# MLP pass: seven-product block schedule, DMA-accumulated low parts for some first-layer weights, reordered second-layer products and gate chunks

A Trainium2 kernel in Tile, reviewed for correctness before it was run.

## The reference

~~~python
import jax, jax.numpy as jnp
from jax import lax
import numpy as np
D_MODEL = 2048
BATCH = 1
SEQ = 256
DEPTH = 2
EPS = 1e-6
N_EVEN = (DEPTH + 1) // 2
N_ODD = DEPTH // 2
D_CONV = D_MODEL // 2
D_POOL = D_MODEL - D_CONV
CONV_WIDTH = 31
POOL_WINDOWS = (2, 4, 8, 16)
POOL_GROUPS = len(POOL_WINDOWS)
POOL_GROUP_DIM = D_POOL // POOL_GROUPS
D_IN = 2 * D_CONV + D_POOL
FOURIER_GROUPS = 8
FOURIER_GROUP_DIM = D_MODEL // FOURIER_GROUPS
D_FF = 4 * D_MODEL
PLE_DIM = 256
kernel_name = "hybrid_conv_pool_fourier_encoder"
def rms_norm(x, g):
    x32 = x.astype(jnp.float32)
    y = x32 * lax.rsqrt(jnp.mean(x32 * x32, axis=-1, keepdims=True) + EPS)
    return (y * g.astype(jnp.float32)).astype(x.dtype)
def layer_norm(x, g, b):
    x32 = x.astype(jnp.float32)
    mu = jnp.mean(x32, axis=-1, keepdims=True)
    xc = x32 - mu
    y = xc * lax.rsqrt(jnp.mean(xc * xc, axis=-1, keepdims=True) + EPS)
    return (y * g.astype(jnp.float32) + b.astype(jnp.float32)).astype(x.dtype)
def conformer_conv(u, conv_w, conv_b, ln_g, ln_b):
    a, gate = jnp.split(u, 2, axis=-1)
    v = a * jax.nn.sigmoid(gate)
    half = CONV_WIDTH // 2
    v = lax.conv_general_dilated(
        v, conv_w[:, None, :], window_strides=(1,), padding=[(half, half)],
        dimension_numbers=("NWC", "WIO", "NWC"), feature_group_count=D_CONV) + conv_b
    return jax.nn.silu(layer_norm(v, ln_g, ln_b))
def multiscale_pool(u, pool_w, pool_scale):
    b, s, _ = u.shape
    ug = u.reshape(b, s, POOL_GROUPS, POOL_GROUP_DIM)
    ug32 = ug.astype(jnp.float32)
    cs = jnp.concatenate([jnp.zeros((b, 1, POOL_GROUPS, POOL_GROUP_DIM), jnp.float32),
                          jnp.cumsum(ug32, axis=1)], axis=1)
    t = np.arange(s)
    means = []
    for gi, win in enumerate(POOL_WINDOWS):
        lo = np.clip(t - win // 2, 0, s - 1)
        hi = np.clip(t + win // 2 - 1, 0, s - 1) + 1
        cnt = (hi - lo).astype(np.float32)[None, :, None]
        csg = cs[:, :, gi]
        means.append((csg[:, hi] - csg[:, lo]) / cnt)
    mixed = (jnp.stack(means, axis=2) - ug32).astype(u.dtype)
    y = jnp.einsum("bsgc,gcd->bsgd", mixed, pool_w).reshape(b, s, D_POOL)
    return y * pool_scale
def fourier_mix(h):
    b, s, d = h.shape
    hg = h.reshape(b, s, FOURIER_GROUPS, FOURIER_GROUP_DIM).astype(jnp.float32)
    f = jnp.fft.fftn(hg, axes=(1, 3), norm="ortho").real
    return f.reshape(b, s, d).astype(h.dtype)
def setup_inputs(seed: int = 0) -> dict:
    key = jax.random.key(seed)
    ks = iter(jax.random.split(key, 32))
    def w(shape, fan_in):
        return jax.random.normal(next(ks), shape, jnp.float32) * (fan_in ** -0.5)
    def gain(shape):
        return 1.0 + 0.1 * jax.random.normal(next(ks), shape, jnp.float32)
    def small(shape):
        return 0.02 * jax.random.normal(next(ks), shape, jnp.float32)
    return {
        "x": jax.random.normal(next(ks), (BATCH, SEQ, D_MODEL), jnp.float32),
        "p": jax.random.normal(next(ks), (DEPTH, BATCH, SEQ, PLE_DIM), jnp.float32),
        "ev_norm": gain((N_EVEN, D_MODEL)),
        "ev_w_in": w((N_EVEN, D_MODEL, D_IN), D_MODEL),
        "ev_conv_w": w((N_EVEN, CONV_WIDTH, D_CONV), CONV_WIDTH),
        "ev_conv_b": small((N_EVEN, D_CONV)),
        "ev_ln_g": gain((N_EVEN, D_CONV)),
        "ev_ln_b": small((N_EVEN, D_CONV)),
        "ev_pool_w": w((N_EVEN, POOL_GROUPS, POOL_GROUP_DIM, POOL_GROUP_DIM), POOL_GROUP_DIM),
        "ev_pool_scale": gain((N_EVEN, D_POOL)),
        "ev_w_out": w((N_EVEN, D_CONV + D_POOL, D_MODEL), D_CONV + D_POOL),
        "od_norm": gain((N_ODD, D_MODEL)),
        "od_w_out": w((N_ODD, D_MODEL, D_MODEL), D_MODEL),
        "mlp_norm": gain((DEPTH, D_MODEL)),
        "mlp_w1": w((DEPTH, D_MODEL, D_FF), D_MODEL),
        "mlp_w2": w((DEPTH, D_FF, D_MODEL), D_FF),
        "ple_norm": gain((DEPTH, D_MODEL)),
        "ple_w_gate": w((DEPTH, D_MODEL, D_MODEL), D_MODEL),
        "ple_w_proj": w((DEPTH, PLE_DIM, D_MODEL), PLE_DIM),
        "final_norm": gain((D_MODEL,)),
    }
def reference(x, p, ev_norm, ev_w_in, ev_conv_w, ev_conv_b, ev_ln_g, ev_ln_b,
              ev_pool_w, ev_pool_scale, ev_w_out, od_norm, od_w_out,
              mlp_norm, mlp_w1, mlp_w2, ple_norm, ple_w_gate, ple_w_proj, final_norm):
    for i in range(DEPTH):
        j = i // 2
        if i % 2 == 0:
            h = rms_norm(x, ev_norm[j])
            u = h @ ev_w_in[j]
            y_conv = conformer_conv(u[..., :2 * D_CONV], ev_conv_w[j], ev_conv_b[j],
                                    ev_ln_g[j], ev_ln_b[j])
            y_pool = multiscale_pool(u[..., 2 * D_CONV:], ev_pool_w[j], ev_pool_scale[j])
            x = x + jnp.concatenate([y_conv, y_pool], axis=-1) @ ev_w_out[j]
        else:
            h = rms_norm(x, od_norm[j])
            x = x + fourier_mix(h) @ od_w_out[j]
        h = rms_norm(x, mlp_norm[i])
        x = x + jnp.square(jax.nn.relu(h @ mlp_w1[i])) @ mlp_w2[i]
        g = jax.nn.sigmoid(rms_norm(x, ple_norm[i]) @ ple_w_gate[i])
        x = x + g * (p[i] @ ple_w_proj[i])
    return rms_norm(x, final_norm)
_drawn_inputs = setup_inputs
def setup_inputs(seed=0):
    import zlib
    import numpy as np
    out = dict(_drawn_inputs(seed))
    spreads = {}
    factors = {'ev_conv_b': 4.056, 'ev_ln_b': 7.707, 'ple_norm': 3.903}
    for name, (base, spread) in spreads.items():
        noise = np.random.default_rng([zlib.crc32(name.encode()), seed]).standard_normal(out[name].shape)
        drawn = base * np.exp(spread * noise) if base else spread * noise
        out[name] = __import__('jax').numpy.asarray(drawn.astype(out[name].dtype))
    for name, factor in factors.items():
        out[name] = (out[name] * factor).astype(out[name].dtype)
    return out
~~~

## The kernel before

This version passed the check below.

~~~python
import math
from contextlib import ExitStack
import numpy as np
import concourse.bass as bass
import concourse.tile as tile
from concourse import mybir
from concourse.masks import make_identity
from concourse._compat import with_exitstack
F32 = mybir.dt.float32
F32R = mybir.dt.float32r
I32 = mybir.dt.int32
AF = mybir.ActivationFunctionType
ALU = mybir.AluOpType
AX = mybir.AxisListType
P = 128
D = 2048
S = 256
DC = 1024
FF = 8192
TAPS = 31
HALF = 15
EPS = 1e-6
LAYERS = 2
PAD = S + 2 * HALF
SE = S + 2
PRIO = 400
RAW_BUFS = 4
RSQRT_MAGIC = float(0x5F3759DF)
R_EV, R_MLP, R_PLE, R_OD, R_CB, R_LG, R_LB, R_PS = 0, 16, 48, 80, 96, 104, 112, 120
PASSES_W_MOVES = ((0, 0), (0, 1), (1, 0))
PASSES_W_STAYS = ((0, 0), (0, 1), (1, 0))
class Weights:
    def __init__(self, nc, raw_pool, hl_pool, split_ahead, load_ahead):
        self.nc, self.raw_pool, self.hl_pool = nc, raw_pool, hl_pool
        self.split_ahead, self.load_ahead = split_ahead, load_ahead
        self.srcs, self.todo, self.raw, self.ready, self.last = [], [], {}, {}, {}
        self.loaded = self.split = self.used = 0
        self.hold = 10 ** 6
    def source(self, src, cols=2048, pieces=1):
        self.srcs.append((src, cols, pieces))
        return len(self.srcs) - 1
    def made(self, steps, lo="vector"):
        for step in steps:
            for r in (step[1][0], step[2][0]) if step[0] == "add" else (step[1][0],):
                self.last[r] = len(self.todo)
        self.todo.append((steps, lo))
    def add(self, src, cols=2048, pieces=1, lo="vector"):
        r, w = self.source(src, cols, pieces), cols // pieces
        self.made([("split", (r, i * w), i * w, w) for i in range(pieces)], lo)
    def add_seven(self, tiles):
        q, parts = 1024, []
        for x, y in tiles:
            x, y = self.source(x), self.source(y)
            parts += [
                [("split", (x, 0))], [("split", (x, q))],
                [("add", (x, 0), (y, 0)), ("split", (y, q))], [("split", (x, 0))],
                [("add", (y, 0), (y, q)), ("split", (y, 0))], [("add", (x, 0), (y, q)), ("split", (x, 0))],
                [("add", (x, 0), (x, q)), ("split", (x, 0))]]
        for k in range(0, len(parts), 2):
            self.made([step + ((i * q, q) if step[0] == "split" else (q,))
                       for i, part in enumerate(parts[k:k + 2]) for step in part])
    def load(self, after_first=None):
        src, cols, pieces = self.srcs[self.loaded]
        t = self.raw_pool.tile([P, 2048], F32, tag="raw", name=f"raw{self.loaded}")
        w = cols // pieces
        for i in range(pieces):
            self.nc.sync.dma_start(out=t[:, i * w:(i + 1) * w], in_=src[:, i * w:(i + 1) * w])
            if i == 0 and after_first:
                after_first()
        self.raw[self.loaded] = t
        self.loaded += 1
    def divide(self, after_first=None):
        n = self.split
        steps, lo = self.todo[n]
        hl = self.hl_pool.tile([P, 2, 2048], F32R, tag="hl", name=f"hl{n}")
        for i, (what, (r, c), other, w) in enumerate(steps):
            src = self.raw[r][:, c:c + w]
            if what == "add":
                self.nc.vector.tensor_tensor(src, src, self.raw[other[0]][:, other[1]:other[1] + w], ALU.add)
                continue
            to = slice(other, other + w)
            self.nc.scalar.activation(hl[:, 0, to], src, AF.Copy)
            getattr(self.nc, lo).tensor_tensor(hl[:, 1, to], src, hl[:, 0, to].bitcast(F32), ALU.subtract)
            if i == 0 and after_first:
                after_first()
        for r in [r for r in self.raw if self.last[r] == n]:
            del self.raw[r]
        self.ready[n] = hl
        self.split += 1
    def sources_of(self, n):
        return max(r for step in self.todo[n][0] for r in ((step[1][0], step[2][0]) if step[0] == "add" else (step[1][0],))) + 1
    def run_ahead(self):
        to_split = min(len(self.todo), self.used + 1 + self.split_ahead, self.hold)
        to_load = self.sources_of(min(len(self.todo), self.used + 1 + self.split_ahead + self.load_ahead) - 1)
        more = True
        while more:
            more = False
            if self.loaded < to_load and len(self.raw) < RAW_BUFS:
                self.load()
                more = True
            if self.split < to_split and self.loaded >= self.sources_of(self.split):
                self.divide()
                more = True
    def next(self):
        self.run_ahead()
        self.used += 1
        return self.ready.pop(self.used - 1)
@with_exitstack
def encoder(ctx: ExitStack, tc: tile.TileContext, a, out: bass.AP):
    nc = tc.nc
    const = ctx.enter_context(tc.tile_pool(name="const", bufs=1))
    raw_pool = ctx.enter_context(tc.tile_pool(name="raw_pool", bufs=RAW_BUFS))
    hl_pool = ctx.enter_context(tc.tile_pool(name="hl_pool", bufs=4))
    act_pool = ctx.enter_context(tc.tile_pool(name="act_pool", bufs=10))
    work = ctx.enter_context(tc.tile_pool(name="work", bufs=2))
    small = ctx.enter_context(tc.tile_pool(name="small", bufs=2))
    mm_pool = ctx.enter_context(tc.tile_pool(name="mm_pool", bufs=3, space=bass.MemoryType.PSUM))
    sm_pool = ctx.enter_context(tc.tile_pool(name="sm_pool", bufs=2, space=bass.MemoryType.PSUM))
    ws = Weights(nc, raw_pool, hl_pool, 3, 2)
    def add_in(j):
        for c in range(4):
            ws.add(a["w_in"][j, c], pieces=4 if j == 0 else 1, lo="vector" if j < 1 or j == 1 and c < 2 else "gpsimd")
    def add_out(n, cs, lo):
        for c in cs:
            ws.add(a["ev_w_out"][n, c], lo=lo)
    for j in (0, 1, 2, 4, 3):
        add_in(j)
    ws.add(a["pool_mean"][0], cols=1024, lo="gpsimd")
    add_in(5)
    ws.add(a["pool_w"][0], cols=1024, lo="gpsimd")
    ws.add(a["pool_mean"][1], cols=1024, lo="gpsimd")
    add_out(0, (2,), "gpsimd")
    ws.add(a["pool_w"][1], cols=1024, lo="gpsimd")
    add_out(2, (2, 3), "gpsimd")
    add_out(0, (3,), "gpsimd")
    add_out(1, (2, 3), "gpsimd")
    add_out(3, (2, 3), "vector")
    for n, c in ((0, 0), (1, 0), (0, 1), (1, 1), (2, 0), (2, 1), (3, 0), (3, 1)):
        add_out(n, (c,), "vector")
    def add_mlp(i):
        def w1(q):
            for c in range(4):
                ws.add(a["mlp_w1"][i, q, c])
        def w2(f, n):
            for q in (2 * f, 2 * f + 1):
                ws.add(a["mlp_w2"][i, n, q])
        def pair(f):
            ws.add_seven([(a["mlp_w2"][i, 0, q], a["mlp_w2"][i, 1, q]) for q in (2 * f, 2 * f + 1)])
        w1(0)
        w1(1)
        for f in range(8):
            if f < 7:
                w1(2 * f + 2)
            w2(f, 2)
            pair(f)
            if f < 7:
                w1(2 * f + 3)
            w2(f, 3)
    def add_ple(i):
        for n in range(4):
            parts = [(a["ple_w_gate"][i, n, c], 2048) for c in range(4)]
            parts.insert(0 if i == LAYERS - 1 and n == 3 else 4, (a["ple_w_proj"][i, n], 1024))
            for src, cols in parts:
                ws.add(src, cols=cols)
    add_mlp(0)
    add_ple(0)
    ws.add(a["dft"], cols=512 + 4 * SE)
    for n in range(4):
        for c in range(4):
            ws.add(a["od_w_out"][n, c])
    add_mlp(1)
    add_ple(1)
    x = const.tile([P, 2, D], F32, name="x")
    vT = const.tile([P, P + 8 * TAPS], F32, name="vT")
    cwT = vT[:, P:].rearrange("p (c k) -> p c k", c=8)
    warm = small.tile([P, 1], F32, name="warm", tag="warm", bufs=1)
    nc.gpsimd.memset(warm, 0.0)
    nc.scalar.activation(warm, warm, AF.Sigmoid)
    nc.sync.dma_start(out=vT, in_=a["vecs"])
    x_in = [act_pool.tile([P, 4, S], F32, tag="act", name=f"x_in{c}") for c in range(4)]
    def load_x(c, k):
        nc.sync.dma_start(out=x_in[c][:, k], in_=a["xT"][c, :, k])
    load_x(0, slice(0, 2))
    ws.load(lambda: load_x(0, slice(2, 4)))
    for c in range(1, 4):
        load_x(c, slice(0, 4))
        if c < 3:
            ws.load()
    ident = const.tile([P, P], F32, name="ident")
    make_identity(nc, ident)
    ones = const.tile([P, P], F32, name="ones")
    nc.gpsimd.memset(ones, 1.0 / DC)
    rows = const.tile([P, S], F32, name="rows")
    sums = const.tile([P, 4 * 512], F32, name="sums")
    later = []
    def in_order():
        return tc.manual_schedule(engines={mybir.EngineType.Activation, mybir.EngineType.DVE})
    def put_off(f, steps=4):
        later.append([steps, f])
    def tick():
        for entry in later[:]:
            entry[0] -= 1
            if entry[0] <= 0:
                later.remove(entry)
                entry[1]()
    def act_tile(name):
        return act_pool.tile([P, 2, 4, S], F32R, tag="act", name=name)
    def divide_psum(dst, src, scale):
        hi, lo = dst
        nc.scalar.activation(hi, src, AF.Identity if scale is not None else AF.Copy,
                             scale=1.0 if scale is None else scale)
        if scale is None:
            nc.vector.tensor_tensor(lo, src, hi.bitcast(F32), ALU.subtract)
        else:
            nc.vector.scalar_tensor_tensor(lo, src, scale, hi.bitcast(F32), ALU.mult, ALU.subtract)
    def rsqrt(y, v, scale, shape, pool, tags):
        m = pool.tile(shape, F32, name="rs_m", tag=tags[0])
        nc.vector.tensor_scalar(m, v, scale, EPS, ALU.mult, ALU.add)
        nc.vector.tensor_single_scalar(y.bitcast(I32), m.bitcast(I32), 1, ALU.logical_shift_right)
        nc.vector.tensor_scalar(y.bitcast(I32), y.bitcast(I32), -1.0, RSQRT_MAGIC, ALU.mult, ALU.add)
        for _ in range(3):
            q = pool.tile(shape, F32, name="rs_q", tag=tags[1])
            nc.vector.scalar_tensor_tensor(q, y, -0.5, y, ALU.mult, ALU.mult)
            nc.vector.tensor_tensor(q, q, m, ALU.mult)
            nc.vector.scalar_tensor_tensor(y, q, 1.5, y, ALU.add, ALU.mult)
    class Norm:
        def __init__(self, name, row, parts=4):
            self.name, self.row = name, row
            self.ssq = small.tile([P, 2, parts], F32, name=f"ssq_{name}", tag="ssq")
            if parts > 4:
                nc.vector.memset(self.ssq, 0.0)
            self.rstd = small.tile([P, 2], F32, name=f"rstd_{name}", tag="rstd")
            self.xT = [None] * 4
        def squares(self, c, ts=(0, 1), cols=slice(0, 512), at=None):
            at = c if at is None else at
            for t in ts:
                junk = work.tile([P, 512], mybir.dt.bfloat16, name="junk", tag="junk", bufs=1)
                nc.scalar.activation(junk[:, cols], x[:, t, c * 512 + cols.start:c * 512 + cols.stop], AF.Square,
                                     accum_out=self.ssq[:, t, at:at + 1])
        def finish(self, ts=slice(0, 2)):
            n = ts.stop - ts.start
            tot = small.tile([P, n], F32, name=f"tot_{self.name}", tag="tot")
            nc.vector.tensor_reduce(tot, self.ssq[:, ts], AX.X, ALU.add)
            rsqrt(self.rstd[:, ts], tot, 1.0 / D, [P, n], small, ("rm", "rq"))
        def scale(self, c, src, hs=(0, 1)):
            if hs[0] == 0:
                self.xT[c] = act_tile(f"xT_{self.name}_{c}")
            xt = self.xT[c]
            for h in hs:
                s = src(h)
                for j in range(2):
                    k = self.row + 4 * c + 2 * h + j
                    divide_psum((xt[:, 0, 2 * h + j], xt[:, 1, 2 * h + j]), s[:, j], vT[:, k:k + 1])
        def chunk(self, c):
            def turned(h):
                tr = sm_pool.tile([P, 2, S], F32, tag="sm", name=f"tr_{self.name}_{c}{h}")
                for j in range(2):
                    k = 4 * c + 2 * h + j
                    for t in range(2):
                        nc.tensor.transpose(tr[:, j, t * P:(t + 1) * P], x[:, t, k * P:(k + 1) * P], ident)
                return tr
            self.squares(c)
            put_off(lambda: self.scale(c, turned))
            if c == 3:
                self.finish()
    def psum_mm(name):
        return mm_pool.tile([P, 1024], F32, tag="mm", name=name)
    def halved(ps):
        return [ps[:, :512], ps[:, 512:]]
    def rows_product(ps, acts, kts, first, last, w=None, ts=(0, 1), cols=slice(0, 512)):
        w = ws.next() if w is None else w
        if not isinstance(ps, list):
            ps = halved(ps)
        for kt in kts:
            for t in ts:
                for i, (s, m) in enumerate(PASSES_W_MOVES):
                    nc.tensor.matmul(ps[t][:, cols],
                                     lhsT=acts[:, s, kt, t * P:(t + 1) * P],
                                     rhs=w[:, m, kt * 512 + cols.start:kt * 512 + cols.stop],
                                     start=first and kt == kts[0] and i == 0,
                                     stop=last and kt == kts[-1] and i == 2)
            tick()
    def cols_product(out_ps, pairs, bank_first):
        n = len(pairs) * 3
        i = 0
        for w, act in pairs:
            for sw, sa in PASSES_W_STAYS:
                nc.tensor.matmul(out_ps, lhsT=w[sw], rhs=act[sa], start=bank_first and i == 0,
                                 stop=i == n - 1, skip_group_check=True)
                i += 1
    def add_to_x(ps, n, scale=None):
        for t in range(2):
            xs = x[:, t, n * 512:(n + 1) * 512]
            if scale is None:
                nc.vector.tensor_tensor(xs, ps[:, t * 512:(t + 1) * 512], xs, ALU.add)
            else:
                nc.vector.scalar_tensor_tensor(xs, ps[:, t * 512:(t + 1) * 512], scale[:, t:t + 1], xs,
                                               ALU.mult, ALU.add)
    def halves(tile_, *idx):
        return tuple(tile_[(slice(None), h) + idx] for h in range(2))
    norm = Norm("ev", R_EV)
    with in_order():
        for c in range(4):
            def x_part(h):
                return x_in[c][:, 2 * h:2 * h + 2]
            if c == 0:
                norm.scale(c, x_part, (0,))
                ws.divide(lambda: norm.scale(c, x_part, (1,)))
            else:
                norm.scale(c, x_part)
                if c == 3:
                    ws.load()
                ws.divide()
            nc.scalar.activation(x_in[c], x_in[c], AF.Square)
            if c:
                nc.vector.tensor_tensor(x_in[0], x_in[0], x_in[c], ALU.add)
    cv = act_pool.tile([P, 8, S], F32, tag="act", name="cv")
    csum = work.tile([P, 2, S], F32, name="csum", tag="once", bufs=1)
    def first_rstd():
        tot = sm_pool.tile([P, 2], F32, tag="sm", name="tot_ev")
        for t in range(2):
            for k in range(4):
                nc.tensor.matmul(tot[:, t:t + 1], lhsT=x_in[0][:, k, t * P:(t + 1) * P], rhs=ones[:, :1],
                                 start=t == 0 and k == 0, stop=k == 3, skip_group_check=True)
        with tc.high_priority(offset=PRIO):
            rsqrt(norm.rstd, tot, DC / D, [P, 2], small, ("rm", "rq"))
    def conv_in(j):
        ps = psum_mm(f"ps_in{j}")
        for c in range(4):
            rows_product(ps, norm.xT[c], range(4), c == 0, c == 3)
            if j == 0 and c == 3:
                first_rstd()
            if j == 1 and c == 1:
                xv = a["x"].rearrange("(t p) d -> p t d", p=P)
                for t in range(2):
                    nc.sync.dma_start(out=x[:, t], in_=xv[:, t])
        v = work.tile([P, 2, S], F32, name="v", tag="sv")
        with tc.high_priority(offset=PRIO):
            for t in range(2):
                sig = work.tile([P, S], F32, name="sig_glu", tag="sr")
                nc.scalar.activation(sig, ps[:, t * 512 + 256:t * 512 + 512], AF.Sigmoid, scale=norm.rstd[:, t:t + 1])
                nc.vector.scalar_tensor_tensor(v[:, t], ps[:, t * 512:t * 512 + 256], norm.rstd[:, t:t + 1], sig,
                                               ALU.mult, ALU.mult)
        put_off(lambda: conv(j, v), 6 if j == 0 else 4)
    def conv(j, v):
        tr = psum_mm(f"tr_v{j}")[:, :512].rearrange("p (e s) -> p e s", e=2)
        for e in range(2):
            for t in range(2):
                nc.tensor.transpose(tr[:, e, t * P:(t + 1) * P], v[:, t, e * P:(e + 1) * P], ident)
        vp = work.tile([P, 2, PAD], F32, name="vp", tag="vp")
        nc.gpsimd.memset(vp[:, :, :HALF], 0.0)
        nc.gpsimd.memset(vp[:, :, HALF + S:], 0.0)
        nc.scalar.copy(vp[:, :, HALF:HALF + S], tr)
        accs = [sm_pool.tile([P, 512], F32, tag="sm", name=f"acc{j}{e}")[:, :S] for e in range(2)]
        for k in range(TAPS):
            for e, acc in enumerate(accs):
                ch = 2 * j + e
                src = vp[:, e, k:k + S]
                if k == 0:
                    nc.vector.tensor_scalar(acc, src, cwT[:, ch, 0:1], vT[:, R_CB + ch:R_CB + ch + 1],
                                            ALU.mult, ALU.add)
                else:
                    nc.vector.scalar_tensor_tensor(acc, src, cwT[:, ch, k:k + 1], acc, ALU.mult, ALU.add)
        for e, acc in enumerate(accs):
            nc.scalar.copy(cv[:, 2 * j + e], acc)
            if j > 0:
                nc.vector.tensor_tensor(csum[:, e], acc, cv[:, e] if j == 1 else csum[:, e], ALU.add)
    def pool_in(j):
        ps = psum_mm(f"ps_pool{j}")
        for c in range(4):
            rows_product(ps, norm.xT[c], range(4), c == 0, c == 3)
        u = act_pool.tile([P, 2, 2, 512], F32R, tag="act", name=f"u{j}")
        with tc.high_priority(offset=PRIO):
            for t in range(2):
                divide_psum((u[:, 0, t], u[:, 1, t]), ps[:, t * 512:(t + 1) * 512], norm.rstd[:, t:t + 1])
        return u
    def pool_mix(j, u):
        wm = ws.next()
        ps = psum_mm(f"ps_mean{j}").rearrange("p (e s) -> p e s", e=4)
        m = act_tile(f"mixed{j}")
        for e in range(4):
            cols_product(ps[:, e], [
                (halves(u, t, slice(e * P, (e + 1) * P)),
                 halves(wm, slice((2 * (e // 2) + t) * S, (2 * (e // 2) + t + 1) * S))) for t in range(2)], e % 2 == 0)
        with tc.high_priority(offset=PRIO):
            for h in range(2):
                divide_psum(halves(m, slice(2 * h, 2 * h + 2)), ps[:, 2 * h:2 * h + 2], None)
        return m
    def pool_map(j, m):
        wp = ws.next()
        ps = psum_mm(f"ps_pw{j}").rearrange("p (e s) -> p e s", e=4)
        y = act_tile(f"y_pool{j}")
        for e in range(4):
            cols_product(ps[:, e], [
                (halves(wp, slice((2 * (e // 2) + k) * 256 + e % 2 * P, (2 * (e // 2) + k) * 256 + (e % 2 + 1) * P)),
                 halves(m, 2 * (e // 2) + k)) for k in range(2)], e % 2 == 0)
        with tc.high_priority(offset=PRIO):
            for e in range(4):
                r = R_PS + 4 * j + e
                divide_psum(halves(y, e), ps[:, e], vT[:, r:r + 1])
        return y
    def layer_norm_mean():
        mean = sm_pool.tile([P, S], F32, tag="sm", name="ln_mean")
        for e in range(2):
            nc.tensor.matmul(mean, lhsT=ones, rhs=csum[:, e], start=e == 0, stop=e == 1)
        sq = act_pool.tile([P, 8, S], F32, tag="act", name="ln_sq")
        with tc.high_priority(offset=PRIO):
            for h in range(2):
                c = slice(4 * h, 4 * h + 4)
                nc.vector.tensor_tensor(cv[:, c], cv[:, c], mean.unsqueeze(1).broadcast_to([P, 4, S]), ALU.subtract)
                nc.scalar.activation(sq[:, c], cv[:, c], AF.Square)
            nc.vector.tensor_tensor(sq[:, :4], sq[:, :4], sq[:, 4:], ALU.add)
            nc.vector.tensor_tensor(sq[:, :2], sq[:, :2], sq[:, 2:4], ALU.add)
        return sq
    def layer_norm_swish(sq):
        var = sm_pool.tile([P, S], F32, tag="sm", name="ln_var")
        for e in range(2):
            nc.tensor.matmul(var, lhsT=ones, rhs=sq[:, e], start=e == 0, stop=e == 1)
        with tc.high_priority(offset=PRIO):
            rs = small.tile([P, S], F32, name="ln_rs", tag="ln_rs", bufs=1)
            rsqrt(rs, var, 1.0, [P, S], work, ("sr", "sv"))
            for j in range(2):
                y = act_tile(f"y_conv{j}")
                for e in range(4):
                    ch = 4 * j + e
                    g, b = (vT[:, r + ch:r + ch + 1] for r in (R_LG, R_LB))
                    nc.vector.tensor_tensor(cv[:, ch], cv[:, ch], rs, ALU.mult)
                    sg = work.tile([P, S], F32, name="sg", tag="sr")
                    nc.scalar.activation(sg, cv[:, ch], AF.Sigmoid, scale=g, bias=b)
                    nc.vector.tensor_scalar(cv[:, ch], cv[:, ch], g, b, ALU.mult, ALU.add)
                    nc.vector.tensor_tensor(sg, sg, cv[:, ch], ALU.mult)
                    nc.scalar.activation(y[:, 0, e], sg, AF.Copy)
                    nc.vector.tensor_tensor(y[:, 1, e], sg, y[:, 0, e].bitcast(F32), ALU.subtract)
                ys[j] = y
    def pool_out(n):
        ps = psum_mm(f"ps_outp{n}")
        for c in (2, 3):
            rows_product(ps, ys[c], range(4), c == 2, c == 3)
        add_to_x(ps, n)
    for j in range(3):
        conv_in(j)
    us = [pool_in(0)]
    conv_in(3)
    ms = [pool_mix(0, us[0])]
    us.append(pool_in(1))
    ys = [None, None, pool_map(0, ms[0])]
    ms.append(pool_mix(1, us[1]))
    pss = [psum_mm("ps_out0")]
    rows_product(pss[0], ys[2], range(4), True, False)
    ys.append(pool_map(1, ms[1]))
    pool_out(2)
    rows_product(pss[0], ys[3], range(4), False, False)
    sq = layer_norm_mean()
    put_off(lambda: layer_norm_swish(sq), 4)
    pss.append(psum_mm("ps_out1"))
    for c in (2, 3):
        rows_product(pss[1], ys[c], range(4), c == 2, False)
    pool_out(3)
    norm = Norm("mlp0", R_MLP)
    for n in range(2):
        rows_product(pss[n], ys[0], range(4), False, False)
    for n in range(4):
        ps = pss[n] if n < 2 else psum_mm(f"ps_out{n}")
        for c in (1,) if n < 2 else (0, 1):
            rows_product(ps, ys[c], range(4), n > 1 and c == 0, c == 1)
        add_to_x(ps, n)
        norm.chunk(n)
    def mlp(i, norm, after):
        hidden, forms = {}, {}
        def scales():
            diag = work.tile([P, S], F32, name="diag", tag="sr")
            for t in range(2):
                nc.vector.tensor_scalar(diag[:, t * P:(t + 1) * P], ident, norm.rstd[:, t:t + 1], None, ALU.mult)
            ps = sm_pool.tile([P, S], F32, tag="sm", name=f"ps_rows{i}")
            nc.tensor.matmul(ps, lhsT=ones, rhs=diag, start=True, stop=True)
            nc.scalar.activation(rows, ps, AF.Copy, scale=float(DC))
        def w1(q):
            pss = [psum_mm(f"ps_h{i}_{q}{p}").rearrange("p (e s n) -> p e s n", e=2, s=2) for p in range(2)]
            for c in range(4):
                w = ws.next()
                blocks = [(p, e, kt, slice(kt * 512 + (2 * p + e) * P, kt * 512 + (2 * p + e + 1) * P))
                          for p in range(2) for e in range(2) for kt in range(4)]
                for p, e, kt, ch in blocks:
                    nc.tensor.matmul(pss[p][:, e], lhsT=w[:, 0, ch], rhs=norm.xT[c][:, :, kt],
                                     start=c == 0 and kt == 0, stop=False, skip_group_check=True)
                    if kt == 3 and e == 1:
                        tick()
                for p, e, kt, ch in blocks:
                    nc.tensor.matmul(pss[p][:, e, 1], lhsT=w[:, 1, ch], rhs=norm.xT[c][:, 0, kt],
                                     start=False, stop=c == 3 and kt == 3, skip_group_check=True)
                    if kt == 3 and e == 1:
                        tick()
            h, ss = act_tile(f"h{i}_{q}"), []
            for p in range(2):
                e = slice(2 * p, 2 * p + 2)
                r = work.tile([P, 2, S], F32, name="relu", tag="sr")
                s = work.tile([P, 2, S], F32, name="relu2", tag="sv")
                with tc.high_priority(offset=PRIO):
                    nc.scalar.activation(r, pss[p][:, :, 1], AF.Copy)
                    nc.vector.tensor_tensor(s, pss[p][:, :, 0], r, ALU.add)
                nc.vector.scalar_tensor_tensor(r, s, 0.0, rows.unsqueeze(1).broadcast_to([P, 2, S]), ALU.max, ALU.mult)
                nc.scalar.activation(s, r, AF.Square)
                nc.scalar.activation(h[:, 0, e], s, AF.Copy)
                nc.vector.tensor_tensor(h[:, 1, e], s, h[:, 0, e].bitcast(F32), ALU.subtract)
                ss.append(s)
            g = act_pool.tile([P, 2, 4, 2, P], F32R, tag="act", name=f"g{i}_{q}")
            a11, a21, a12, a22 = ss[0][:, :, :P], ss[0][:, :, P:], ss[1][:, :, :P], ss[1][:, :, P:]
            u, v = (work.tile([P, 2, 2, P], F32, name=f"form{k}", tag="sr") for k in range(2))
            nc.vector.tensor_tensor(v[:, 0], a11, a21, ALU.subtract)
            nc.vector.tensor_tensor(u[:, 0], a22, a21, ALU.subtract)
            nc.vector.tensor_tensor(u[:, 1], a11, u[:, 0], ALU.add)
            nc.vector.tensor_tensor(v[:, 1], a12, u[:, 1], ALU.subtract)
            for k, src in enumerate((u, v)):
                to = slice(2 * k, 2 * k + 2)
                nc.scalar.activation(g[:, 0, to], src, AF.Copy)
                nc.vector.tensor_tensor(g[:, 1, to], src, g[:, 0, to].bitcast(F32), ALU.subtract)
            hidden[q], forms[q] = h, g
        def w2(f, n):
            ps = psum_mm(f"ps_o{i}_{f}_{n}")
            for q in (2 * f, 2 * f + 1):
                rows_product(ps, hidden[q], range(4), q == 2 * f, q == 2 * f + 1)
            add_to_x(ps, n)
        def pair(f):
            p15, p76, p23 = psum_mm(f"ps_s{i}_{f}a"), None, psum_mm(f"ps_s{i}_{f}b")
            p4 = sm_pool.tile([P, 512], F32, tag="sm", name=f"ps_s{i}_{f}d")
            k = 0
            for q in (2 * f, 2 * f + 1):
                h, g = hidden[q], forms[q]
                for what in range(7):
                    if k % 2 == 0:
                        w = ws.next()
                    if what == 4 and p76 is None:
                        p76 = psum_mm(f"ps_s{i}_{f}c")
                    out_ps = (lambda: p15[:, :512], lambda: p23[:, :512], lambda: p23[:, 512:], lambda: p15[:, 512:],
                              lambda: p76[:, :512], lambda: p76[:, 512:], lambda: p4)[what]()
                    for kt in range(2):
                        for m, (s, j) in enumerate(PASSES_W_MOVES):
                            act = (h[:, s, kt, :P], h[:, s, 2 + kt, :P], g[:, s, 3, kt], g[:, s, 0, kt],
                                   g[:, s, 2, kt], g[:, s, 1, kt], h[:, s, 2 + kt, P:])[what]
                            col = (k % 2) * 1024 + kt * 512
                            nc.tensor.matmul(out_ps, lhsT=act, rhs=w[:, j, col:col + 512],
                                             start=q % 2 == 0 and kt == 0 and m == 0,
                                             stop=q % 2 == 1 and kt == 1 and m == 2)
                    tick()
                    k += 1
                    if q % 2 == 0:
                        continue
                    if what == 2:
                        nc.vector.tensor_tensor(x[:, 0, :1024], p23, x[:, 0, :1024], ALU.add)
                    elif what in (3, 5):
                        ps, to = (p15, sums[:, :1024]) if what == 3 else (p76, sums[:, 1024:])
                        if f == 0:
                            nc.scalar.activation(to, ps, AF.Copy)
                        else:
                            nc.vector.tensor_tensor(to, ps, to, ALU.add)
                    elif what == 6:
                        nc.vector.tensor_tensor(x[:, 1, :512], p4, x[:, 1, :512], ALU.add)
        def pair_end():
            m1, m5, m7, m6 = (sums[:, k * 512:(k + 1) * 512] for k in range(4))
            c11, c12, c21, c22 = (x[:, t, n * 512:(n + 1) * 512] for t in range(2) for n in range(2))
            add, sub = ((lambda to, p, q, op=op: nc.vector.tensor_tensor(to, p, q, op)) for op in (ALU.add, ALU.subtract))
            add(c11, c11, m1)
            sub(m6, m6, m1)
            sub(c21, c21, m6)
            add(c21, c21, m7)
            after.chunk(0)
            sub(m5, m6, m5)
            add(c12, c12, m5)
            add(c22, c22, m5)
            sub(c22, c22, m7)
            after.chunk(1)
        put_off(scales, 10)
        w1(0)
        w1(1)
        for f in range(8):
            if f < 7:
                w1(2 * f + 2)
            w2(f, 2)
            if f == 7:
                after.chunk(2)
            pair(f)
            if f == 7:
                pair_end()
            else:
                w1(2 * f + 3)
            w2(f, 3)
            if f == 7:
                after.chunk(3)
    def embed(i, norm, after, gate_chunk=None, order=None):
        pt = work.tile([P, 2, S], F32, name="pt", tag="sv")
        nc.sync.dma_start(out=pt, in_=a["pT"][i])
        pT = act_pool.tile([P, 2, 2, S], F32R, tag="act", name=f"pT{i}")
        divide_psum(halves(pT), pt, None)
        for n in range(4):
            final = gate_chunk is not None and n == 3
            if final:
                pg = [psum_mm(f"ps_g{i}_{n}{k}") for k in range(3)]
                pe = [sm_pool.tile([P, 512], F32, tag="sm", name=f"ps_e{i}_{n}{t}") for t in range(2)]
                rows_product(pe, pT, range(2), True, True)
            else:
                pg = psum_mm(f"ps_g{i}_{n}")
                pe = psum_mm(f"ps_e{i}_{n}")
            if n == 3:
                ws.hold = ws.used + 7
            pe, pg = (halved(k) if not isinstance(k, list) else k for k in (pe, pg))
            def gated(t, cols=slice(0, 512), pg=pg):
                xs = x[:, t, n * 512 + cols.start:n * 512 + cols.stop]
                with tc.high_priority(offset=PRIO):
                    g = work.tile([P, 512], F32, name="gate", tag="sr")[:, cols]
                    nc.scalar.activation(g, pg[t][:, cols], AF.Sigmoid, scale=norm.rstd[:, t:t + 1])
                    nc.vector.tensor_tensor(g, pe[t][:, cols], g, ALU.mult)
                    nc.vector.tensor_tensor(xs, xs, g, ALU.add)
            if final:
                w = [ws.next() for _ in range(4)]
                for c in range(4):
                    rows_product(pg[:1], norm.xT[c], range(4), c == 0, c == 3, w[c], (0,))
                gated(0)
                gate_chunk(n, 0, 512)
                for h in range(2):
                    cols = slice(h * 256, (h + 1) * 256)
                    for c in range(4):
                        rows_product([None, pg[1 + h]], norm.xT[c], range(4), c == 0, c == 3, w[c], (1,), cols)
                    gated(1, cols, [None, pg[1 + h]])
                    gate_chunk(n, 1, cols.stop)
            else:
                for c in range(4):
                    rows_product(pg, norm.xT[c], range(4), c == 0, c == 3)
                rows_product(pe, pT, range(2), True, True)
                if order is not None and n == 3:
                    order.enter_context(in_order())
                for t in range(2):
                    gated(t)
                if gate_chunk is not None:
                    gate_chunk(n, None, None)
                else:
                    after.chunk(n)
    nple = Norm("ple0", R_PLE)
    mlp(0, norm, nple)
    norm = Norm("od", R_OD)
    order = ctx.enter_context(ExitStack())
    embed(0, nple, norm, order=order)
    dft = ws.next()
    zs, fs = [], []
    top = work.tile([P, 2, 2, P], F32R, name="top", tag="once", bufs=1)
    nc.gpsimd.memset(top.bitcast(F32), 0.0)
    for c in range(4):
        if c < 3:
            both = psum_mm(f"ps_z{c}").rearrange("p (g t d) -> p g t d", g=2, t=2)
            ps = [both[:, g] for g in range(2)]
        else:
            ps = [sm_pool.tile([P, 2, 256], F32, tag="sm", name=f"ps_z{c}{g}") for g in range(2)]
        for g in range(2):
            for k in range(2):
                for t in range(2):
                    for i, (s, m) in enumerate(PASSES_W_MOVES):
                        nc.tensor.matmul(ps[g][:, t], lhsT=norm.xT[c][:, s, 2 * g + k, t * P:(t + 1) * P],
                                         rhs=dft[:, m, k * 256:(k + 1) * 256],
                                         start=k == 0 and t == 0 and i == 0, stop=k == 1 and i == 2,
                                         skip_group_check=True)
            tick()
            tick()
        z = act_pool.tile([P, 2, 2, 2, 256], F32R, tag="act", name=f"z{c}")
        for t in range(2):
            if c < 3:
                divide_psum(halves(z, slice(None), t), both[:, :, t], norm.rstd[:, t:t + 1])
            else:
                for g in range(2):
                    divide_psum(halves(z, g, t), ps[g][:, t], norm.rstd[:, t:t + 1])
        for t in range(2):
            nc.gpsimd.tensor_copy(top[:, :, t, 2 * c:2 * c + 2], z[:, :, :, t, P])
        nc.gpsimd.memset(z[:, :, :, :, P:P + 1].bitcast(F32), 0.0)
        zs.append(z)
    def mix(c):
        ps = psum_mm(f"ps_f{c}").rearrange("p (g s) -> p g s", g=2)
        for g in range(2):
            cols_product(ps[:, g, :SE], [
                (halves(zs[c], g, t, slice(odd * P, (odd + 1) * P)),
                 halves(dft, slice(512 + (2 * odd + t) * SE, 512 + (2 * odd + t + 1) * SE)))
                for odd in range(2) for t in range(2)], True)
        f = act_tile(f"f{c}")
        for rev, s in enumerate((slice(0, S), slice(S, 0, -1))):
            divide_psum(halves(f, slice(rev, 4, 2)), ps[:, :, s], None)
        fs.append(f)
    mix(0)
    mix(1)
    ps = sm_pool.tile([P, 512], F32, tag="sm", name="ps_top")[:, :SE]
    cols_product(ps, [(halves(top, t), halves(dft, slice(512 + t * SE, 512 + (t + 1) * SE))) for t in range(2)], True)
    tops = work.tile([8, 2, S], F32R, name="tops", tag="vp")
    divide_psum((tops[:, 0], tops[:, 1]), ps[:8, :S], None)
    ws.hold = len(ws.todo)
    ws.run_ahead()
    mix(2)
    mix(3)
    order.close()
    for g in range(8):
        nc.gpsimd.dma_start(out=fs[g // 2][0:1, :, 2 * (g % 2) + 1].bitcast(F32), in_=tops[g:g + 1].bitcast(F32))
    norm = Norm("mlp1", R_MLP + 16)
    for n in range(4):
        ps = psum_mm(f"ps_od{n}")
        for c in range(4):
            rows_product(ps, fs[c], range(4), c == 0, c == 3)
        add_to_x(ps, n)
        norm.chunk(n)
    nple = Norm("ple1", R_PLE + 16)
    mlp(1, norm, nple)
    gfin = act_pool.tile([P, D], F32, tag="act", name="gfin")
    nc.scalar.dma_start(out=gfin, in_=a["final_norm"].partition_broadcast(P))
    fin = Norm("fin", None, 5)
    ov = out.rearrange("(t p) d -> p t d", p=P)
    def last(n, t, upto):
        if t is None:
            fin.squares(n)
            cols = slice(n * 512, (n + 1) * 512)
            for t in range(2):
                nc.vector.tensor_tensor(x[:, t, cols], x[:, t, cols], gfin[:, cols], ALU.mult)
            return
        with tc.high_priority(offset=PRIO):
            if t == 0:
                fin.squares(n, (t,))
            else:
                fin.squares(n, (t,), slice(upto - 256, upto), n + upto // 512)
            if upto < 512:
                return
            fin.finish(slice(t, t + 1))
            r = fin.rstd[:, t:t + 1]
            c = [x[:, t, i * 512:(i + 1) * 512] for i in range(4)]
            nc.vector.tensor_scalar(c[0], c[0], r, None, ALU.mult)
            nc.scalar.activation(c[1], c[1], AF.Copy, scale=r)
            nc.sync.dma_start(out=ov[:, t, :1024], in_=x[:, t, :1024])
            nc.vector.scalar_tensor_tensor(c[3], c[3], r, gfin[:, 1536:], ALU.mult, ALU.mult)
            nc.scalar.activation(c[2], c[2], AF.Copy, scale=r)
            nc.sync.dma_start(out=ov[:, t, 1024:], in_=x[:, t, 1024:])
    embed(1, nple, None, last)
def _tiles(w, k=512, n=512):
    kk, nn = w.shape
    w = w.reshape(kk // k, k // P, P, nn // n, n).transpose(3, 0, 2, 1, 4)
    return np.ascontiguousarray(w).reshape(nn // n, kk // k, P, k // P * n)
def _pool_mean():
    m = np.zeros((S, 4, S), np.float64)
    t = np.arange(S)
    for g, win in enumerate((2, 4, 8, 16)):
        lo = np.clip(t - win // 2, 0, S - 1)
        hi = np.clip(t + win // 2 - 1, 0, S - 1) + 1
        for s in range(S):
            m[lo[s]:hi[s], g, s] = 1.0 / (hi[s] - lo[s])
            m[s, g, s] -= 1.0
    m = m.reshape(2, P, 2, 2, S).transpose(2, 1, 3, 0, 4)
    return np.ascontiguousarray(m.reshape(2, P, 1024)).astype(np.float32)
def _dft():
    k = np.arange(256)
    ang = 2.0 * np.pi / 256.0
    ch = np.concatenate([np.cos(ang * (np.outer(k, np.arange(129)) % 256)),
                         -np.sin(ang * (np.outer(k, np.arange(1, 128)) % 256))], axis=1)
    e = np.outer(k, np.arange(SE)) % 256
    parts = [m.reshape(2, P, -1).transpose(1, 0, 2).reshape(P, -1) / 16.0 for m in (ch, np.cos(ang * e), np.sin(ang * e))]
    return np.ascontiguousarray(np.concatenate(parts, axis=1)).astype(np.float32)
def _fourier_rows(w):
    order = np.concatenate([np.arange(129), 256 - np.arange(1, 128)])
    return w.reshape(8, 256, D)[:, order].reshape(D, D)
def kernel(**inputs):
    import concourse.bacc as _bacc
    from concourse.bass_utils import run_bass_kernel_spmd as _run
    i = {k: np.asarray(v) for k, v in inputs.items()}
    w_in = i["ev_w_in"][0]
    w_in = np.concatenate(
        [p for j in range(4) for p in (w_in[:, 256 * j:256 * j + 256], w_in[:, DC + 256 * j:DC + 256 * j + 256])]
        + [w_in[:, 2 * DC:]], axis=1)
    proj = [i["ple_w_proj"][l].reshape(2, P, 4, 512).transpose(2, 1, 0, 3).reshape(4, P, 1024) for l in range(LAYERS)]
    conv_w = i["ev_conv_w"][0]
    vecs = np.concatenate([i[n].reshape(-1) for n in (
        "ev_norm", "mlp_norm", "ple_norm", "od_norm", "ev_conv_b", "ev_ln_g", "ev_ln_b", "ev_pool_scale")])
    arrays = {
        "x": i["x"][0],
        "xT": i["x"][0].T.reshape(4, 4, P, S).transpose(0, 2, 1, 3),
        "pT": i["p"][:, 0].transpose(0, 2, 1).reshape(LAYERS, 2, P, S).transpose(0, 2, 1, 3),
        "vecs": np.concatenate([vecs.reshape(P, P).T, conv_w.reshape(TAPS, 8, P).transpose(2, 1, 0).reshape(P, 8 * TAPS)], axis=1),
        "final_norm": i["final_norm"],
        "w_in": _tiles(w_in),
        "pool_mean": _pool_mean(),
        "pool_w": i["ev_pool_w"][0].reshape(2, 2, 2, P, 256).transpose(0, 3, 1, 2, 4).reshape(2, P, 1024),
        "ev_w_out": _tiles(i["ev_w_out"][0]),
        "dft": _dft(),
        "od_w_out": _tiles(_fourier_rows(i["od_w_out"][0])),
        "mlp_w1": np.stack([_tiles(i["mlp_w1"][l]) for l in range(LAYERS)]),
        "mlp_w2": np.stack([_tiles(i["mlp_w2"][l]) for l in range(LAYERS)]),
        "ple_w_gate": np.stack([_tiles(i["ple_w_gate"][l]) for l in range(LAYERS)]),
        "ple_w_proj": np.stack(proj),
    }
    nc = _bacc.Bacc("TRN2", target_bir_lowering=False, num_devices=1, dynamic_dma_scratch_size=2048)
    feed, aps = {}, {}
    for name, v in arrays.items():
        v = np.ascontiguousarray(v)
        feed[f"in_{name}"] = v
        aps[name] = nc.dram_tensor(f"in_{name}", v.shape, mybir.dt.from_np(v.dtype), kind="ExternalInput").ap()
    out = nc.dram_tensor("out_0", (S, D), F32, kind="ExternalOutput").ap()
    with tile.TileContext(nc) as tc, tc.manual_schedule(engines={mybir.EngineType.PE, mybir.EngineType.SP}):
        encoder(tc, aps, out)
    r = _run(nc, [feed], core_ids=[0])
    return r.results[0]["out_0"].reshape(1, S, D)
~~~

## The change

The change eases VectorE load and waiting in the two MLP blocks. For some `mlp_w1` tiles the low half of the high/low split is no longer a VectorE subtraction: ScalarE writes the negated high half, and an accumulating GpSimd DMA adds the original weight from DRAM. The seven block products get a new order per tile (`SEVEN`), so the PSUM pair of products 1 and 5 completes and is gathered earlier. `w2(f, 3)` moves ahead of `pair(f)` for the first seven groups. The gate product takes chunk 2 first, so the transposes of chunks 0 and 1 can be deferred longer.

~~~diff
--- before.py
+++ after.py
@@ -24,8 +24,9 @@
 PAD = S + 2 * HALF
 SE = S + 2
 PRIO = 400
 RAW_BUFS = 4
+SEVEN = (1, 2, 5, 3, 6, 7, 4), (1, 5, 2, 6, 3, 4, 7)
 RSQRT_MAGIC = float(0x5F3759DF)
 R_EV, R_MLP, R_PLE, R_OD, R_CB, R_LG, R_LB, R_PS = 0, 16, 48, 80, 96, 104, 112, 120
 PASSES_W_MOVES = ((0, 0), (0, 1), (1, 0))
 PASSES_W_STAYS = ((0, 0), (0, 1), (1, 0))
@@ -48,15 +49,16 @@
         r, w = self.source(src, cols, pieces), cols // pieces
         self.made([("split", (r, i * w), i * w, w) for i in range(pieces)], lo)
     def add_seven(self, tiles):
         q, parts = 1024, []
-        for x, y in tiles:
+        for k, (x, y) in enumerate(tiles):
             x, y = self.source(x), self.source(y)
-            parts += [
-                [("split", (x, 0))], [("split", (x, q))],
-                [("add", (x, 0), (y, 0)), ("split", (y, q))], [("split", (x, 0))],
-                [("add", (y, 0), (y, q)), ("split", (y, 0))], [("add", (x, 0), (y, q)), ("split", (x, 0))],
-                [("add", (x, 0), (x, q)), ("split", (x, 0))]]
+            made = {1: [("split", (x, 0))], 2: [("split", (x, q))], 3: [("split", (y, q))],
+                    5: [("add", (x, 0), (y, 0)), ("split", (x, 0))],
+                    6: [("add", (x, 0), (y, q)), ("split", (x, 0))],
+                    7: [("add", (y, 0), (y, q)), ("split", (y, 0))],
+                    4: [("add", (x, 0), (x, q)), ("split", (x, 0))]}
+            parts += [made[p] for p in SEVEN[k]]
         for k in range(0, len(parts), 2):
             self.made([step + ((i * q, q) if step[0] == "split" else (q,))
                        for i, part in enumerate(parts[k:k + 2]) for step in part])
     def load(self, after_first=None):
@@ -79,9 +81,13 @@
                 self.nc.vector.tensor_tensor(src, src, self.raw[other[0]][:, other[1]:other[1] + w], ALU.add)
                 continue
             to = slice(other, other + w)
             self.nc.scalar.activation(hl[:, 0, to], src, AF.Copy)
-            getattr(self.nc, lo).tensor_tensor(hl[:, 1, to], src, hl[:, 0, to].bitcast(F32), ALU.subtract)
+            if lo == "dma":
+                self.nc.scalar.activation(hl[:, 1, to], hl[:, 0, to].bitcast(F32), AF.Copy, scale=-1.0)
+                self.nc.gpsimd.dma_start(out=hl[:, 1, to], in_=self.srcs[r][0][:, c:c + w], accum_op=ALU.add)
+            else:
+                getattr(self.nc, lo).tensor_tensor(hl[:, 1, to], src, hl[:, 0, to].bitcast(F32), ALU.subtract)
             if i == 0 and after_first:
                 after_first()
         for r in [r for r in self.raw if self.last[r] == n]:
             del self.raw[r]
@@ -139,9 +145,9 @@
         add_out(n, (c,), "vector")
     def add_mlp(i):
         def w1(q):
             for c in range(4):
-                ws.add(a["mlp_w1"][i, q, c])
+                ws.add(a["mlp_w1"][i, q, c], lo="dma" if q % 2 == 0 and q and c in (1, 2) else "vector")
         def w2(f, n):
             for q in (2 * f, 2 * f + 1):
                 ws.add(a["mlp_w2"][i, n, q])
         def pair(f):
@@ -151,15 +157,17 @@
         for f in range(8):
             if f < 7:
                 w1(2 * f + 2)
             w2(f, 2)
-            pair(f)
+            if f == 7:
+                pair(f)
+            w2(f, 3)
             if f < 7:
+                pair(f)
                 w1(2 * f + 3)
-            w2(f, 3)
     def add_ple(i):
         for n in range(4):
-            parts = [(a["ple_w_gate"][i, n, c], 2048) for c in range(4)]
+            parts = [(a["ple_w_gate"][i, n, c], 2048) for c in (2, 0, 1, 3)]
             parts.insert(0 if i == LAYERS - 1 and n == 3 else 4, (a["ple_w_proj"][i, n], 1024))
             for src, cols in parts:
                 ws.add(src, cols=cols)
     add_mlp(0)
@@ -250,18 +258,18 @@
                 s = src(h)
                 for j in range(2):
                     k = self.row + 4 * c + 2 * h + j
                     divide_psum((xt[:, 0, 2 * h + j], xt[:, 1, 2 * h + j]), s[:, j], vT[:, k:k + 1])
-        def chunk(self, c):
+        def chunk(self, c, steps=4):
             def turned(h):
                 tr = sm_pool.tile([P, 2, S], F32, tag="sm", name=f"tr_{self.name}_{c}{h}")
                 for j in range(2):
                     k = 4 * c + 2 * h + j
                     for t in range(2):
                         nc.tensor.transpose(tr[:, j, t * P:(t + 1) * P], x[:, t, k * P:(k + 1) * P], ident)
                 return tr
             self.squares(c)
-            put_off(lambda: self.scale(c, turned))
+            put_off(lambda: self.scale(c, turned), steps)
             if c == 3:
                 self.finish()
     def psum_mm(name):
         return mm_pool.tile([P, 1024], F32, tag="mm", name=name)
@@ -520,73 +528,76 @@
             for q in (2 * f, 2 * f + 1):
                 rows_product(ps, hidden[q], range(4), q == 2 * f, q == 2 * f + 1)
             add_to_x(ps, n)
         def pair(f):
-            p15, p76, p23 = psum_mm(f"ps_s{i}_{f}a"), None, psum_mm(f"ps_s{i}_{f}b")
-            p4 = sm_pool.tile([P, 512], F32, tag="sm", name=f"ps_s{i}_{f}d")
+            tiles = {}
+            def psum(p):
+                key, half = {1: ("a", 0), 5: ("a", 1), 2: ("b", 0), 3: ("b", 1), 7: ("c", 0), 6: ("c", 1), 4: ("d", 0)}[p]
+                if key not in tiles:
+                    name = f"ps_s{i}_{f}{key}"
+                    tiles[key] = sm_pool.tile([P, 512], F32, tag="sm", name=name) if key == "d" else psum_mm(name)
+                return tiles[key][:, half * 512:(half + 1) * 512]
+            def gather(p):
+                if p == 3:
+                    nc.vector.tensor_tensor(x[:, 0, :1024], tiles["b"], x[:, 0, :1024], ALU.add)
+                elif p == 4:
+                    nc.vector.tensor_tensor(x[:, 1, :512], tiles["d"], x[:, 1, :512], ALU.add)
+                elif p in (5, 7):
+                    ps, to = (tiles["a"], sums[:, :1024]) if p == 5 else (tiles["c"], sums[:, 1024:])
+                    if f == 0:
+                        nc.scalar.activation(to, ps, AF.Copy)
+                    else:
+                        nc.vector.tensor_tensor(to, ps, to, ALU.add)
             k = 0
             for q in (2 * f, 2 * f + 1):
                 h, g = hidden[q], forms[q]
-                for what in range(7):
+                for p in SEVEN[q % 2]:
                     if k % 2 == 0:
                         w = ws.next()
-                    if what == 4 and p76 is None:
-                        p76 = psum_mm(f"ps_s{i}_{f}c")
-                    out_ps = (lambda: p15[:, :512], lambda: p23[:, :512], lambda: p23[:, 512:], lambda: p15[:, 512:],
-                              lambda: p76[:, :512], lambda: p76[:, 512:], lambda: p4)[what]()
                     for kt in range(2):
                         for m, (s, j) in enumerate(PASSES_W_MOVES):
-                            act = (h[:, s, kt, :P], h[:, s, 2 + kt, :P], g[:, s, 3, kt], g[:, s, 0, kt],
-                                   g[:, s, 2, kt], g[:, s, 1, kt], h[:, s, 2 + kt, P:])[what]
+                            act = {1: h[:, s, kt, :P], 2: h[:, s, 2 + kt, :P], 4: h[:, s, 2 + kt, P:], 5: g[:, s, 0, kt],
+                                   6: g[:, s, 1, kt], 7: g[:, s, 2, kt], 3: g[:, s, 3, kt]}[p]
                             col = (k % 2) * 1024 + kt * 512
-                            nc.tensor.matmul(out_ps, lhsT=act, rhs=w[:, j, col:col + 512],
+                            nc.tensor.matmul(psum(p), lhsT=act, rhs=w[:, j, col:col + 512],
                                              start=q % 2 == 0 and kt == 0 and m == 0,
                                              stop=q % 2 == 1 and kt == 1 and m == 2)
                     tick()
                     k += 1
-                    if q % 2 == 0:
-                        continue
-                    if what == 2:
-                        nc.vector.tensor_tensor(x[:, 0, :1024], p23, x[:, 0, :1024], ALU.add)
-                    elif what in (3, 5):
-                        ps, to = (p15, sums[:, :1024]) if what == 3 else (p76, sums[:, 1024:])
-                        if f == 0:
-                            nc.scalar.activation(to, ps, AF.Copy)
-                        else:
-                            nc.vector.tensor_tensor(to, ps, to, ALU.add)
-                    elif what == 6:
-                        nc.vector.tensor_tensor(x[:, 1, :512], p4, x[:, 1, :512], ALU.add)
+                    if q % 2:
+                        gather(p)
         def pair_end():
             m1, m5, m7, m6 = (sums[:, k * 512:(k + 1) * 512] for k in range(4))
             c11, c12, c21, c22 = (x[:, t, n * 512:(n + 1) * 512] for t in range(2) for n in range(2))
             add, sub = ((lambda to, p, q, op=op: nc.vector.tensor_tensor(to, p, q, op)) for op in (ALU.add, ALU.subtract))
             add(c11, c11, m1)
             sub(m6, m6, m1)
             sub(c21, c21, m6)
             add(c21, c21, m7)
-            after.chunk(0)
+            after.chunk(0, 7)
             sub(m5, m6, m5)
             add(c12, c12, m5)
             add(c22, c22, m5)
             sub(c22, c22, m7)
-            after.chunk(1)
+            after.chunk(1, 9)
         put_off(scales, 10)
         w1(0)
         w1(1)
         for f in range(8):
             if f < 7:
                 w1(2 * f + 2)
             w2(f, 2)
-            if f == 7:
-                after.chunk(2)
+            if f < 7:
+                w2(f, 3)
+                pair(f)
+                w1(2 * f + 3)
+                continue
+            after.chunk(2)
             pair(f)
-            if f == 7:
+            with tc.high_priority(offset=PRIO):
                 pair_end()
-            else:
-                w1(2 * f + 3)
             w2(f, 3)
-            if f == 7:
-                after.chunk(3)
+            after.chunk(3)
     def embed(i, norm, after, gate_chunk=None, order=None):
         pt = work.tile([P, 2, S], F32, name="pt", tag="sv")
         nc.sync.dma_start(out=pt, in_=a["pT"][i])
         pT = act_pool.tile([P, 2, 2, S], F32R, tag="act", name=f"pT{i}")
@@ -611,21 +622,21 @@
                     nc.vector.tensor_tensor(g, pe[t][:, cols], g, ALU.mult)
                     nc.vector.tensor_tensor(xs, xs, g, ALU.add)
             if final:
                 w = [ws.next() for _ in range(4)]
-                for c in range(4):
-                    rows_product(pg[:1], norm.xT[c], range(4), c == 0, c == 3, w[c], (0,))
+                for k, c in enumerate((2, 0, 1, 3)):
+                    rows_product(pg[:1], norm.xT[c], range(4), k == 0, k == 3, w[k], (0,))
                 gated(0)
                 gate_chunk(n, 0, 512)
                 for h in range(2):
                     cols = slice(h * 256, (h + 1) * 256)
-                    for c in range(4):
-                        rows_product([None, pg[1 + h]], norm.xT[c], range(4), c == 0, c == 3, w[c], (1,), cols)
+                    for k, c in enumerate((2, 0, 1, 3)):
+                        rows_product([None, pg[1 + h]], norm.xT[c], range(4), k == 0, k == 3, w[k], (1,), cols)
                     gated(1, cols, [None, pg[1 + h]])
                     gate_chunk(n, 1, cols.stop)
             else:
-                for c in range(4):
-                    rows_product(pg, norm.xT[c], range(4), c == 0, c == 3)
+                for k, c in enumerate((2, 0, 1, 3)):
+                    rows_product(pg, norm.xT[c], range(4), k == 0, k == 3)
                 rows_product(pe, pT, range(2), True, True)
                 if order is not None and n == 3:
                     order.enter_context(in_order())
                 for t in range(2):
~~~

## The check

The check is the build for the chip, then a run in the instruction-level simulator with its race detector on. The run must end, and the outputs must be finite and agree with the reference within bounds. The ways it can end:

A. it passes
B. a data race: two accesses to the same memory (SBUF, PSUM or DRAM) that nothing orders, a PSUM bank conflict among them
C. a semaphore race: a wait that different increments can meet, or an increment or clear that is not ordered with a wait and can change what the wait sees
D. deadlock or hang: instructions wait on each other for ever, whether the build finds the cycle, the simulator stops, or the run times out
E. NaN or inf turns up in an output or on the way
F. wrong values: finite, but they differ from the reference by more than the check allows
G. a read of memory that was never written or still holds another tile's data, or an access out of bounds
H. the build refuses the kernel: no space, an operand or instruction that the hardware rules do not allow, or a check of the builder such as low-precision accumulation
I. the chip stops the program with an error

## The review, before the run

**Weight order against consumer order.** The queue is positional, so any mismatch would multiply by the wrong tile.
- `add_mlp` queues, for f < 7, w1(2f+2), w2(f,2), w2(f,3), pair, w1(2f+3). For f = 7 it queues w2(7,2), pair, w2(7,3). `mlp` consumes in exactly that order.
- `add_ple` queues gates as (2, 0, 1, 3). Both branches of `embed` walk the same tuple, and the final branch indexes `w[k]`. The projection still goes first only for the final n.

**In-place sums in `add_seven`.** x0 must be split for 1, then hold x0+y0 for 5, +yq for 6 and +xq for 4. y0 may change for 7 only after 5.
- `(1,2,5,3,6,7,4)` and `(1,5,2,6,3,4,7)` both respect this.
- xq and yq are never altered.
- Fourteen parts make seven entries, and `pair` calls `ws.next()` on even k, seven times.
- `sources_of` stays monotone. Raw x, y, x', y' need at most the four buffers, and y is released at entry 2.

**Products and PSUM.** The `act` dictionary and bank table reproduce the old pairing for all seven products.
- Each product owns one 2 KiB bank, so `start` on the even q clears only its own bits.
- On odd q the order is 1, 5, 2, 6, 3, 4, 7. `gather(5)` follows 1 and 5, `gather(3)` follows 2 and 3, and `gather(7)` follows 6 and 7. No bank is read half accumulated.
- Tiles a, b, c take the three `mm` slots and d takes one `sm` slot, for seven banks in all.
- `sums` keeps the order m1, m5, m7, m6.

**Deferred transposes.** `chunk(2)` fires at tick 4 of the fourteen in `pair(7)`, before d's first write.
- `chunk(0, 7)` fires at tick 7 of the eight in `w2(7,3)`.
- `chunk(1, 9)` fires at tick 1 of the first gate product, and `chunk(3)` at its tick 4.
- The gate order 2, 0, 1, 3 therefore never meets `xT[c] is None`.

**Activation slots (10).** In steady state there are four xT plus three h/g pairs, which is 10. Moving `w2(f,3)` before `pair` frees h earlier. At the end of layer 1 the count is h14, g14, h15, g15, four xT, `gfin` and `pT`: 10, which fits without waiting.

**High priority on `pair_end`.** Its x and `sums` accesses are ordinary tracked dependencies. `junk` has one buffer, but `chunk(2)` squares do not depend on `pair`, so no cycle forms.

**DMA path.** This is the least trusted place: `nc.gpsimd.dma_start(out=hl[:, 1, to], in_=self.srcs[r][0][:, c:c + w], accum_op=ALU.add)`.
- Ordering: ScalarE writes `hl[:, 1]` as −hi, the DMA accumulates into it, and PE reads it. All three go through the same tile, so Tile orders the write-after-write and the read.
- Each byte is accumulated once. The DRAM weight is read only, and the `mlp_w1` raw tile is not modified, so the re-read equals what ScalarE saw.
- Legality: the Trainium skill's DMA page allows accumulate and cast only from GpSimd, and this DMA uses both (F32 to F32R). A row is 2048 elements, exactly the page's CCE maximum.
- Scratch: `dynamic_dma_scratch_size=2048` gives 128 sixteen-byte descriptors per ring partition. With 128 rows over 16 engines, about nine per engine are needed on the write side.
- Numerics: −hi + w in fp32, then rounded to F32R, equals the old subtraction. If the cast were applied to the source before the add, the low part would collapse to zero for 14 of 64 `mlp_w1` tiles per layer. No line here rules that out, nor a refusal of F32R as an accumulate type.

**Initialisation.** The ScalarE copy writes all of `hl[:, 1]` before the accumulate reads it. `ssq` is filled for all four chunks before `finish`.

Everything in the reordering closes by count. The residual risk is the dtype behaviour of the accumulating DMA.

A 70%, B 4%, C 2%, D 4%, E 1%, F 8%, G 2%, H 8%, I 1%

Forecast: A

## The result

The version passed the check. It also gave the right result on a Trainium2 chip.

## Which parts matter

Each of these was run through the same check:

- the change without its part at lines 83 to 161 (from `getattr(self.nc, lo).tensor_tensor(hl[:, 1, to], src, hl[:, 0, to].bit`) of the kernel before: gave wrong values ("output 0 (1, 256, 2048): relative error 1.150e+00 (under 2e-2 is asked for); farthest at (0, 47, 908): -6.479872703552246 for 1.6171363592147827")

## Why

**Positional weight queue.** `next()` pops by count and knows nothing of which tile a consumer wants, so `add_mlp` must list tiles in the order in which `mlp` uses them. For f < 7 both now go w1(2f+2), w2(f,2), w2(f,3), pair, w1(2f+3). For f = 7 both go w2(7,2), pair, w2(7,3). The gate tiles are queued by `for c in (2, 0, 1, 3)`, the same tuple that both branches of `embed` walk.

The run with lines 83 to 161 left out decides this point. It restores the old queue order while the consumers keep the new one. For f < 7, after w1(2f+2) and w2(f,2), the queue then yields seven pair tiles, four w1 tiles and two w2 tiles. The consumers ask for two, seven and four. The totals are both 13, so nothing runs short. `w2(f, 3)` takes the first two pair tiles, `pair` takes the other five plus two w1 tiles, and w1 takes two w1 and two w2 tiles. The gate chunks are mispaired too. Every tile is 2048 wide, so no shape objects. The result was finite and wrong, with relative error 1.150. That run does not separate the two mismatches, and it also removes the DMA path.

**In-place sums.** Product 5 does `("add", (x, 0), (y, 0))`, 6 then adds y's second half to the same x half, and 4 adds x's second half after that. Product 7 overwrites y's first half. Both `SEVEN` tuples keep 1 before 5, 5 before 6, 6 before 4, and 5 before 7. A tuple with 7 ahead of 5 would feed a wrong sum into 5 with no error at build (not run).

**Gathers.** On the odd q the order is 1, 5, 2, 6, 3, 4, 7. `gather(5)` follows 1, `gather(3)` follows 2, and `gather(7)` follows 6, so each two-bank read finds both halves complete. Each product has its own bank, so `start` on the even q cannot clear a neighbour's bits. `gather` keys on the second product of each pair; a tuple with 6 after 7 on the odd q would gather c too early (not run).

**Deferred transposes.** `after.chunk(0, 7)` fires within the eight ticks of `w2(7,3)`, and `after.chunk(1, 9)` at the first tick of the gate product. Chunk 2 has already been made during `pair`, and the gate starts with it. Chunk 0 is needed after four gate ticks and chunk 1 after eight. Steps of 13 for chunk 0 would leave `xT[0]` as None when `rows_product` subscripts it (not run).

**Accumulating DMA.** ScalarE writes `hl[:, 1, to]` as the negated high half, the DMA adds the DRAM weight there, and the matmuls read it. All three name the same tile, so each is a tracked dependency. The source is a DRAM input that nothing writes. Within one transfer each element is named once. It is issued from GpSimd, as both accumulate and a float32r destination demand. The build, the race detector and the chip run accepted it.

**Not settled.** The check does not show how exact the low half is. If rounding before the add had made it zero, the loss would be only the part that the high half drops. Whether that would exceed the 2e-2 bound was not run. No run isolates the DMA path, the `SEVEN` order or the new tick counts.

## On a chip

The simulator's pass leaves open how the DMA hardware orders the accumulate's read and write of `hl[:, 1]` against its neighbours: by the Trainium skill's DMA page nothing holds those bytes in between, so the DMA has to wait for the ScalarE write before it, and the readers have to wait for the DMA's completion. The chip run gave the right result here, but one right run does not measure the accuracy of the low half.

## The review in hindsight

The forecast was right, and the deciding step was the first one: "The queue is positional, so any mismatch would multiply by the wrong tile." The run with that part left out gave finite wrong values, which fits this step.

One flaw lies in the weighing of the DMA. The review says "the low part would collapse to zero for 14 of 64 `mlp_w1` tiles per layer" and keeps 8% on wrong values, without asking how large the resulting error would be. The low half is only a correction to the high half, so its loss need not break a relative bound.

The scratch count is also thin. "about nine per engine are needed" is the page's figure for a 1 MiB transfer to 128 partitions, which is the size and shape of this one, but the page does not say that an accumulating, casting transfer needs the same number.

## What to carry to other kernels

When a kernel prefetches weights into a queue popped by position, list the producer's order beside the consumer's for every trip, the last one included. Equal totals and equal tile shapes hide a mismatch, and the run without the queue's part returned finite wrong values. When a change adds an accumulating DMA, check the issuing engine, that something orders the seed before it and the reader after it, and that no destination element is named twice.
